# GLA intra-chunk levels: the key-side decay products move from the vector engine to GPSIMD

A Trainium2 kernel in raw Bass, reviewed for correctness before it was run.

## The reference

~~~python
import math
import jax, jax.numpy as jnp
from jax import lax
import numpy as np
D_MODEL = 1024
BATCH = 1
SEQ = 512
DEPTH = 1
DEC_BATCH = 8
DEC_SEQ = 8
PAST_LEN = 4096
PAGE_SIZE = 128
EPS = 1e-6
D_FF = ((8 * D_MODEL // 3 + 127) // 128) * 128
GLA_WIDTH = D_MODEL // 2
GLA_HEADS = 4
GLA_DV = GLA_WIDTH // GLA_HEADS
GLA_DK = GLA_DV // 2
GLA_QK_WIDTH = GLA_HEADS * GLA_DK
GLA_GATE_RANK = 16
GLA_TAU = 16.0
GLA_CHUNK = 16
S5_WIDTH = D_MODEL - GLA_WIDTH
S5_P = 16
S5_GROUPS = S5_WIDTH // S5_P
S5_N = 64
S5_DT_MIN = 0.001
S5_DT_MAX = 0.1
MIX_WIDTH = GLA_WIDTH + S5_WIDTH
CROSS_HEADS = 4
CROSS_DH = D_MODEL // CROSS_HEADS
MEM_LEN = 256
IN_SIZES = (GLA_QK_WIDTH, GLA_QK_WIDTH, GLA_WIDTH, GLA_GATE_RANK, GLA_WIDTH, S5_WIDTH)
IN_WIDTH = sum(IN_SIZES)
SPLIT_POINTS = tuple(int(s) for s in np.cumsum(IN_SIZES)[:-1])
kernel_name = "hymba_gla_s5_macaron_decode_step"
def rms_norm(x, g):
    xf = x.astype(jnp.float32)
    y = xf * lax.rsqrt(jnp.mean(xf * xf, axis=-1, keepdims=True) + EPS)
    return (y * g.astype(jnp.float32)).astype(x.dtype)
def swiglu(x, w_gu, w_down):
    g, u = jnp.split(x @ w_gu, 2, axis=-1)
    return (jax.nn.silu(g) * u) @ w_down
def gla_recurrence(q, k, v, log_a, s0):
    bsz, t, h, _ = q.shape
    dv = v.shape[-1]
    n_chunks = -(-t // GLA_CHUNK)
    pad = n_chunks * GLA_CHUNK - t
    def to_chunks(a):
        a = jnp.pad(a, ((0, 0), (0, pad), (0, 0), (0, 0)))
        return a.reshape(bsz, n_chunks, GLA_CHUNK, h, a.shape[-1]).transpose(1, 0, 3, 2, 4)
    qc, kc, vc, lc = to_chunks(q), to_chunks(k), to_chunks(v), to_chunks(log_a)
    bc = jnp.cumsum(lc, axis=3)
    causal = jnp.tril(jnp.ones((GLA_CHUNK, GLA_CHUNK), dtype=bool))[:, :, None]
    def step(s, inp):
        qi, ki, vi, bi = inp
        o_inter = jnp.einsum('bhtd,bhde->bhte', qi * jnp.exp(bi), s)
        rel = bi[:, :, :, None, :] - bi[:, :, None, :, :]
        decay = jnp.exp(jnp.where(causal, rel, -jnp.inf))
        scores = jnp.einsum('bhtd,bhsd,bhtsd->bhts', qi, ki, decay)
        o_intra = jnp.einsum('bhts,bhse->bhte', scores, vi)
        b_last = bi[:, :, -1:, :]
        s_new = jnp.exp(b_last[:, :, 0, :])[..., None] * s + jnp.einsum(
            'bhsd,bhse->bhde', ki * jnp.exp(b_last - bi), vi)
        return s_new, o_inter + o_intra
    s_final, o = lax.scan(step, s0, (qc, kc, vc, bc))
    o = o.transpose(1, 0, 3, 2, 4).reshape(bsz, n_chunks * GLA_CHUNK, h, dv)[:, :t]
    return o, s_final
def s5_discretise(lambda_re, lambda_im, log_dt, b_re, b_im):
    lr = lambda_re.astype(jnp.float32)
    li = lambda_im.astype(jnp.float32)
    dt = jnp.exp(log_dt.astype(jnp.float32))[:, None]
    mag = jnp.exp(dt * lr)
    ab_re = mag * jnp.cos(dt * li)
    ab_im = mag * jnp.sin(dt * li)
    den = lr * lr + li * li
    coef_re = ((ab_re - 1.0) * lr + ab_im * li) / den
    coef_im = (ab_im * lr - (ab_re - 1.0) * li) / den
    br = b_re.astype(jnp.float32)
    bi = b_im.astype(jnp.float32)
    bb_re = coef_re[..., None] * br - coef_im[..., None] * bi
    bb_im = coef_re[..., None] * bi + coef_im[..., None] * br
    return ab_re, ab_im, bb_re, bb_im
def complex_affine_combine(e1, e2):
    a1r, a1i, b1r, b1i = e1
    a2r, a2i, b2r, b2i = e2
    return (a2r * a1r - a2i * a1i,
            a2r * a1i + a2i * a1r,
            a2r * b1r - a2i * b1i + b2r,
            a2r * b1i + a2i * b1r + b2i)
def s5_mixer(u, x0_re, x0_im, lambda_re, lambda_im, log_dt, b_re, b_im, c_re, c_im, d_skip, w_glu, b_glu):
    ab_re, ab_im, bb_re, bb_im = s5_discretise(lambda_re, lambda_im, log_dt, b_re, b_im)
    bu_re = jnp.einsum('btgp,gnp->btgn', u, bb_re)
    bu_im = jnp.einsum('btgp,gnp->btgn', u, bb_im)
    first_re = bu_re[:, :1] + (ab_re * x0_re - ab_im * x0_im)[:, None]
    first_im = bu_im[:, :1] + (ab_re * x0_im + ab_im * x0_re)[:, None]
    bu_re = jnp.concatenate([first_re, bu_re[:, 1:]], axis=1)
    bu_im = jnp.concatenate([first_im, bu_im[:, 1:]], axis=1)
    a_re = jnp.broadcast_to(ab_re, bu_re.shape)
    a_im = jnp.broadcast_to(ab_im, bu_im.shape)
    _, _, xr, xi = lax.associative_scan(complex_affine_combine, (a_re, a_im, bu_re, bu_im), axis=1)
    y = (jnp.einsum('btgn,gpn->btgp', xr, c_re.astype(jnp.float32))
         - jnp.einsum('btgn,gpn->btgp', xi, c_im.astype(jnp.float32))
         + d_skip.astype(jnp.float32) * u)
    z = jax.nn.gelu(y)
    out = z * jax.nn.sigmoid(jnp.einsum('btgp,gpq->btgq', z, w_glu.astype(jnp.float32))
                             + b_glu.astype(jnp.float32))
    return out, xr[:, -1], xi[:, -1]
def memory_kv(mem, g_mem, w_ckv):
    bsz = mem.shape[0]
    k, v = jnp.split(rms_norm(mem, g_mem) @ w_ckv, 2, axis=-1)
    return (k.reshape(bsz, MEM_LEN, CROSS_HEADS, CROSS_DH),
            v.reshape(bsz, MEM_LEN, CROSS_HEADS, CROSS_DH))
def cross_attend(xn, mem_k, mem_v, w_cq, w_co):
    bsz, t, _ = xn.shape
    q = (xn @ w_cq).reshape(bsz, t, CROSS_HEADS, CROSS_DH)
    s = jnp.einsum('bthd,bmhd->bhtm', q, mem_k).astype(jnp.float32) * (CROSS_DH ** -0.5)
    p = jax.nn.softmax(s, axis=-1).astype(mem_v.dtype)
    o = jnp.einsum('bhtm,bmhd->bthd', p, mem_v).reshape(bsz, t, D_MODEL)
    return o @ w_co
def trunk_layer(x, s_gla0, s5_re0, s5_im0, mem_k, mem_v, w):
    bsz, t, _ = x.shape
    f32 = jnp.float32
    h = x + 0.5 * swiglu(rms_norm(x, w['g_ffn1']), w['w_ffn1_gu'], w['w_ffn1_down'])
    u = rms_norm(h, w['g_mix'])
    q, k, v, zg, r, us5 = jnp.split(u @ w['w_in'], SPLIT_POINTS, axis=-1)
    q = q.reshape(bsz, t, GLA_HEADS, GLA_DK).astype(f32) * (GLA_DK ** -0.5)
    k = k.reshape(bsz, t, GLA_HEADS, GLA_DK).astype(f32)
    v = v.reshape(bsz, t, GLA_HEADS, GLA_DV).astype(f32)
    log_a = jax.nn.log_sigmoid(zg.astype(f32) @ w['w_gla_gate'].astype(f32)
                               + w['b_gla_gate'].astype(f32)) / GLA_TAU
    log_a = log_a.reshape(bsz, t, GLA_HEADS, GLA_DK)
    o, s_gla = gla_recurrence(q, k, v, log_a, s_gla0.astype(f32))
    o = rms_norm(o, w['g_gla_out']) * jax.nn.silu(r.reshape(bsz, t, GLA_HEADS, GLA_DV).astype(f32))
    o_s5, s5_re, s5_im = s5_mixer(
        us5.reshape(bsz, t, S5_GROUPS, S5_P).astype(f32), s5_re0.astype(f32), s5_im0.astype(f32),
        w['s5_lambda_re'], w['s5_lambda_im'], w['s5_log_dt'], w['s5_b_re'], w['s5_b_im'],
        w['s5_c_re'], w['s5_c_im'], w['s5_d'], w['s5_w_glu'], w['s5_b_glu'])
    mix = jnp.concatenate([o.reshape(bsz, t, GLA_WIDTH), o_s5.reshape(bsz, t, S5_WIDTH)], axis=-1)
    h = h + mix.astype(x.dtype) @ w['w_out']
    h = h + cross_attend(rms_norm(h, w['g_cross']), mem_k, mem_v, w['w_cq'], w['w_co'])
    h = h + 0.5 * swiglu(rms_norm(h, w['g_ffn2']), w['w_ffn2_gu'], w['w_ffn2_down'])
    return h, s_gla, s5_re, s5_im
def setup_inputs(seed: int = 0) -> dict:
    key = jax.random.key(seed)
    ks = iter(jax.random.split(key, 48))
    f32 = jnp.float32
    def nrm(shape, scale):
        return jax.random.normal(next(ks), shape, f32) * scale
    def gain(shape):
        return jnp.ones(shape, f32) + nrm(shape, 0.02)
    L = DEPTH
    inp = {}
    inp['x_prompt'] = nrm((BATCH, SEQ, D_MODEL), 1.0)
    inp['x_sample'] = nrm((DEC_BATCH, DEC_SEQ, D_MODEL), 1.0)
    inp['state_gla'] = nrm((L, DEC_BATCH, GLA_HEADS, GLA_DK, GLA_DV), 1.0)
    inp['state_s5_re'] = nrm((L, DEC_BATCH, S5_GROUPS, S5_N), 0.1)
    inp['state_s5_im'] = nrm((L, DEC_BATCH, S5_GROUPS, S5_N), 0.1)
    inp['cache_mem_k'] = nrm((L, DEC_BATCH, MEM_LEN, CROSS_HEADS, CROSS_DH), 1.0)
    inp['cache_mem_v'] = nrm((L, DEC_BATCH, MEM_LEN, CROSS_HEADS, CROSS_DH), 1.0)
    inp['mem_prompt'] = nrm((BATCH, MEM_LEN, D_MODEL), 1.0)
    inp['g_ffn1'] = gain((L, D_MODEL))
    inp['w_ffn1_gu'] = nrm((L, D_MODEL, 2 * D_FF), D_MODEL ** -0.5)
    inp['w_ffn1_down'] = nrm((L, D_FF, D_MODEL), D_FF ** -0.5)
    inp['g_mix'] = gain((L, D_MODEL))
    inp['w_in'] = nrm((L, D_MODEL, IN_WIDTH), D_MODEL ** -0.5)
    inp['w_gla_gate'] = nrm((L, GLA_GATE_RANK, GLA_QK_WIDTH), GLA_GATE_RANK ** -0.5)
    inp['b_gla_gate'] = nrm((L, GLA_QK_WIDTH), 0.1)
    inp['g_gla_out'] = gain((L, GLA_DV))
    inp['s5_lambda_re'] = -0.5 + nrm((L, S5_GROUPS, S5_N), 0.01)
    inp['s5_lambda_im'] = (math.pi * jnp.broadcast_to(jnp.arange(S5_N, dtype=f32), (L, S5_GROUPS, S5_N))
                           + nrm((L, S5_GROUPS, S5_N), 0.01))
    inp['s5_log_dt'] = jax.random.uniform(next(ks), (L, S5_GROUPS), f32,
                                          math.log(S5_DT_MIN), math.log(S5_DT_MAX))
    inp['s5_b_re'] = nrm((L, S5_GROUPS, S5_N, S5_P), (2.0 * S5_P) ** -0.5)
    inp['s5_b_im'] = nrm((L, S5_GROUPS, S5_N, S5_P), (2.0 * S5_P) ** -0.5)
    inp['s5_c_re'] = nrm((L, S5_GROUPS, S5_P, S5_N), (2.0 * S5_N) ** -0.5)
    inp['s5_c_im'] = nrm((L, S5_GROUPS, S5_P, S5_N), (2.0 * S5_N) ** -0.5)
    inp['s5_d'] = nrm((L, S5_GROUPS, S5_P), 1.0)
    inp['s5_w_glu'] = nrm((L, S5_GROUPS, S5_P, S5_P), S5_P ** -0.5)
    inp['s5_b_glu'] = nrm((L, S5_GROUPS, S5_P), 0.1)
    inp['w_out'] = nrm((L, MIX_WIDTH, D_MODEL), MIX_WIDTH ** -0.5)
    inp['g_cross'] = gain((L, D_MODEL))
    inp['g_mem'] = gain((L, D_MODEL))
    inp['w_cq'] = nrm((L, D_MODEL, D_MODEL), D_MODEL ** -0.5)
    inp['w_ckv'] = nrm((L, D_MODEL, 2 * D_MODEL), D_MODEL ** -0.5)
    inp['w_co'] = nrm((L, D_MODEL, D_MODEL), D_MODEL ** -0.5)
    inp['g_ffn2'] = gain((L, D_MODEL))
    inp['w_ffn2_gu'] = nrm((L, D_MODEL, 2 * D_FF), D_MODEL ** -0.5)
    inp['w_ffn2_down'] = nrm((L, D_FF, D_MODEL), D_FF ** -0.5)
    inp['g_final'] = gain((D_MODEL,))
    return inp
def reference(x_prompt, x_sample, state_gla, state_s5_re, state_s5_im, cache_mem_k, cache_mem_v,
              mem_prompt, g_ffn1, w_ffn1_gu, w_ffn1_down, g_mix, w_in, w_gla_gate, b_gla_gate,
              g_gla_out, s5_lambda_re, s5_lambda_im, s5_log_dt, s5_b_re, s5_b_im, s5_c_re, s5_c_im,
              s5_d, s5_w_glu, s5_b_glu, w_out, g_cross, g_mem, w_cq, w_ckv, w_co, g_ffn2,
              w_ffn2_gu, w_ffn2_down, g_final):
    bp = x_prompt.shape[0]
    f32 = jnp.float32
    hp, hs = x_prompt, x_sample
    gla_p, re_p, im_p, mk_p, mv_p = [], [], [], [], []
    gla_s, re_s, im_s = [], [], []
    for l in range(DEPTH):
        w = {
            'g_ffn1': g_ffn1[l], 'w_ffn1_gu': w_ffn1_gu[l], 'w_ffn1_down': w_ffn1_down[l],
            'g_mix': g_mix[l], 'w_in': w_in[l], 'w_gla_gate': w_gla_gate[l], 'b_gla_gate': b_gla_gate[l],
            'g_gla_out': g_gla_out[l], 's5_lambda_re': s5_lambda_re[l], 's5_lambda_im': s5_lambda_im[l],
            's5_log_dt': s5_log_dt[l], 's5_b_re': s5_b_re[l], 's5_b_im': s5_b_im[l],
            's5_c_re': s5_c_re[l], 's5_c_im': s5_c_im[l], 's5_d': s5_d[l], 's5_w_glu': s5_w_glu[l],
            's5_b_glu': s5_b_glu[l], 'w_out': w_out[l], 'g_cross': g_cross[l], 'w_cq': w_cq[l],
            'w_co': w_co[l], 'g_ffn2': g_ffn2[l], 'w_ffn2_gu': w_ffn2_gu[l], 'w_ffn2_down': w_ffn2_down[l],
        }
        mk, mv = memory_kv(mem_prompt, g_mem[l], w_ckv[l])
        hp, sg, sr, si = trunk_layer(
            hp,
            jnp.zeros((bp, GLA_HEADS, GLA_DK, GLA_DV), f32),
            jnp.zeros((bp, S5_GROUPS, S5_N), f32),
            jnp.zeros((bp, S5_GROUPS, S5_N), f32),
            mk, mv, w)
        gla_p.append(sg); re_p.append(sr); im_p.append(si); mk_p.append(mk); mv_p.append(mv)
        hs, sg, sr, si = trunk_layer(hs, state_gla[l], state_s5_re[l], state_s5_im[l],
                                     cache_mem_k[l], cache_mem_v[l], w)
        gla_s.append(sg); re_s.append(sr); im_s.append(si)
    y_prompt = rms_norm(hp, g_final)
    y_sample = rms_norm(hs, g_final)
    return (y_prompt, y_sample,
            jnp.stack(gla_p), jnp.stack(re_p), jnp.stack(im_p), jnp.stack(mk_p), jnp.stack(mv_p),
            jnp.stack(gla_s), jnp.stack(re_s), jnp.stack(im_s))
_drawn_inputs = setup_inputs
def setup_inputs(seed=0):
    import zlib
    import numpy as np
    out = dict(_drawn_inputs(seed))
    spreads = {}
    factors = {'g_ffn1': 5.317,
     'g_gla_out': 36.258,
     's5_lambda_re': 63.246,
     's5_c_re': 28.823,
     's5_c_im': 27.763,
     's5_b_glu': 89.583,
     'g_cross': 31.514,
     'g_mem': 7.47,
     'g_ffn2': 7.599,
     'g_final': 25.48,
     's5_w_glu': 3.209}
    for name, (base, spread) in spreads.items():
        noise = np.random.default_rng([zlib.crc32(name.encode()), seed]).standard_normal(out[name].shape)
        drawn = base * np.exp(spread * noise) if base else spread * noise
        out[name] = __import__('jax').numpy.asarray(drawn.astype(out[name].dtype))
    for name, factor in factors.items():
        out[name] = (out[name] * factor).astype(out[name].dtype)
    return out
~~~

## The kernel before

This version passed the check below.

Parts that the change does not touch are left out, as marked.

~~~python
import math
from contextlib import ExitStack
import concourse.bass as bass
from concourse import mybir
F32 = mybir.dt.float32
F32R = mybir.dt.float32r
I32 = mybir.dt.int32
ALU = mybir.AluOpType
ACT = mybir.ActivationFunctionType
AX = mybir.AxisListType.X
P = 128
D = 1024
KD = D // P
TP, NB, BT = 512, 8, 8
TS = NB * BT
T = TP + TS
TH = T // 2
NT = (T + P - 1) // P
F = 2816
FT = F // P
FGROUPS = (8, 8, 6)
EPS = 1e-6
H, DK, DV, RANK = 4, 64, 128, 16
TAU = 16.0
CH = 64
LEVELS = (1, 2, 4, 8, 16, 32)
NCH = TP // CH
G, N5, P5 = 32, 64, 16
L5 = 8
C5P = TP // L5
C5 = T // L5
M = 256
CD = 256
TWO_PI = 6.283185307179586
PI_A, PI_B = 6.28125, 0.0019350051879882812
PI_C = TWO_PI - PI_A - PI_B
LN2_HI, LN2_LO = 0.693359375, -2.12194440054690581e-4
ROUND = 12582912.0
MW = 10752
C_ID, C_SCAN, C_MASK, C_CHUNK, C_BATCH = 0, P, P + T, P + T + 7 * CH, P + T + 7 * CH + C5P
C_END = C_BATCH + NB
G_FFN1, G_MIX, G_CROSS, G_FFN2, G_FINAL, G_MEM = range(6)
def hymba_kernel(nc, A, O, consts):
    with ExitStack() as ctx:
        def sb(name, shape, dt=F32):
            return ctx.enter_context(nc.sbuf_tensor(name, shape, dt))
        def alias(name, floats):
            with nc.sbuf_tensor(name, [P, floats], F32) as t:
                return t
        sems = {}
        def S(name):
            if name not in sems:
                sems[name] = ctx.enter_context(nc.semaphore(name))
# ... lines 54 to 76 left out
        R = sb("R", [P, T])
# ... lines 78 to 80 left out
        AR = sb("AR", [P, 16 * T + MW])
        PR = AR[:, 0:16 * T].rearrange("p (f t) -> p f t", t=T)
        MM = AR[:, 16 * T:16 * T + MW]
# ... lines 84 to 93 left out
        PS = ctx.enter_context(nc.psum_tensor("PS", [P, 8, 512], F32))
# ... lines 95 to 105 left out
        EB, KE, QE = view(MM, 0, 2, T), view(Hs, 1152, 2, T), view(MM, 3456, 2, T)
        ke_rel = QE
        E = (view(MM, 1152, 2, T), view(Hs, 4608, 2, T))
        GG = (view(MM, 2304, 2, T), view(Hs, 0, 2, T))
# ... lines 110 to 121 left out
        QM = view(MM, 9168, 2, NB, TS)
# ... lines 123 to 127 left out
        CA = view(MM, 0, G, L5 + 1, P5)
# ... lines 129 to 135 left out
        TT = view(Hs, 4096, G, P)
# ... lines 137 to 143 left out
        WT = view(AR, 5120, G, L5, P5)
# ... lines 145 to 151 left out
        SF = Xs[:, 2304:6400]
        UT = SF[0:C5, :].rearrange("p (g s q) -> p g s q", g=G, s=L5)
# ... lines 154 to 156 left out
        SG = Xs[:, 6400:8704]
        XS = view(SG, 0, G, C5)
# ... lines 159 to 166 left out
        KVT = view(MM, 0, 16, M)
        KVN = view(MM, 4096, 2, 2 * D)
# ... lines 169 to 171 left out
        msq = view(MM, 6144, D)
        qT = PR[:, 0:8, :]
        PT = view(AR, 8 * T, H, 2, TP)
        KB = [view(Xs, 4096, 2, D), view(Xs, 6144, 2, D), view(MM, 0, 2, D), view(MM, 2048, 2, D)]
        KBT = view(MM, 8192, KD, M)
# ... lines 177 to 180 left out
        PTz = view(MM, 4096, 2, H, NB, 4 * BT)
        yy = PR[:, 0:8, :]
        YB = (4, 6, 0, 4, 6)
        yo = view(MM, 0, NT, D)
# ... lines 185 to 191 left out
        def ffn(which):
            f0 = 0
            for i, nf in enumerate(FGROUPS):
                add("gu", A[f"w_ffn{which}_gu"], 2 * nf, KD, 0, (f0 * P, F + f0 * P, P), f0=f0 + (which - 1) * FT)
                add("down", A[f"w_ffn{which}_down"], KD, nf, f0 * P, (0, P, 2 * P),
                    norm=(1 if which == 1 else 4) if i == 2 else None, half=True)
                f0 += nf
        ffn(1)
# ... lines 200 to 224 left out
        y_out = S("y_out")
        def level_count(r):
            return 3 * r if r <= 4 else 12 + 2 * (r - 4)
        block = ctx.enter_context(nc.Block())
        class Mark:
# ... lines 230 to 238 left out
        def _(e):
# ... lines 240 to 242 left out
            def parameters(i):
                with nc.allow_non_contiguous_dma(reason="16-column rows of w_in, small parameters"):
# ... lines 245 to 256 left out
                    if i == 4:
                        e.dma_start(dd, A["s5_d"][0].rearrange("g p -> p g")).then_inc(S("d_s5"), 16)
                        for a, nm in enumerate(("state_s5_re", "state_s5_im")):
                            part = A[nm][0].rearrange("(j b) g n -> (b g) j n", j=2)
                            e.dma_start(x0n[:, :, 64 * a:64 * a + 64], part).then_inc(S("x0n_in"), 16)
# ... lines 262 to 294 left out
            for n in range(2 * NB):
# ... lines 296 to 299 left out
                elif n < 4 + NB:
                    e.wait_ge(S("kbt_mm"), 2 * (n - 4) + 2)
                else:
                    e.wait_ge(S("pvs_mm"), n - 4 - NB + 1)
                kv_src = A["cache_mem_k" if n < NB else "cache_mem_v"][0, n % NB]
                e.dma_start(KB[n % 4], kv_src.rearrange("(j p) h d -> p j (h d)", p=P)).then_inc(kb_in[n % 4], 16)
            for n in range(groups[W_O]["n0"] + 4, len(blocks)):
                load(n)
            for n, j in enumerate((0, 1, 2, 3, 4)):
                w = min(P, T - j * P)
                e.wait_ge(S("yo_a" if j % 2 else "yo_d"), j // 2 + 1)
                dst = O["y_p"][0, j * P:(j + 1) * P, :] if j < 4 else O["y_s"].rearrange("b t d -> (b t) d")
                e.dma_start(dst, yo[0:w, j, :]).then_inc(y_out, 16)
            e.wait_ge(y_out, 16 * NT)
        @block.gpsimd
        def _(e):
# ... lines 316 to 332 left out
            TTT, TSC = e.tensor_tensor, e.tensor_scalar
# ... lines 334 to 421 left out
                        gg = slice(g, g + 8)
                        tv = view(AR, 0, 8, n, P5)
                        def over_j(t):
                            return t[:, gg, None, :].broadcast_to([P, 8, n, P5])
                        def over_q(t):
                            return t[:, gg, :][:, :, :, None].broadcast_to([P, 8, n, P5])
                        mul(out[:, gg], over_j(U), over_q(p_r))
                        mul(tv, over_j(V), over_q(p_i))
                        own(TTT(out[:, gg], out[:, gg], tv, ALU.add))
                    e.sem_inc(S(name), 1)
                a8r, a8i = one_col(pr, 8), one_col(pi, 8)
                t8 = view(prep, 0, NB, G)
                mul(s1, x0, a8r[:, None, :].broadcast_to([P, NB, G]))
                mul(t8, x0s, a8i[:, None, :].broadcast_to([P, NB, G]))
                own(TTT(s1[0:64], s1[0:64], t8[0:64], ALU.subtract))
                own(TTT(s1[64:128], s1[64:128], t8[64:128], ALU.add))
                def double():
                    times(t0, t1, cs, sn, cs, sn, t2, dr)
                    mul(t2, t0, t0)
                    mul(dr, t1, t1)
                    own(TTT(t2, t2, dr, ALU.add))
                    own(TSC(t2, t2, -0.5, 1.5, ALU.mult, ALU.add))
                    mul(cs, t0, t2)
                    mul(sn, t1, t2)
                for _ in range(3):
                    double()
                own(e.memset(tc[:, :, 0:1], 1.0))
                own(e.memset(sg[:, :, 0:1], 0.0))
                for w in (1, 2, 4, 8, 16, 32):
                    times(tc[:, :, w:2 * w], sg[:, :, w:2 * w], tc[:, :, 0:w], sg[:, :, 0:w], wide(cs, w), wide(sn, w),
                          view(AR, 0, G, w), view(AR, 2048, G, w))
                    if w < 32:
                        double()
                own(TSC(sg[64:128], sg[64:128], -1.0, None, ALU.mult))
                e.sem_inc(S("tables_ok"), 1)
            sums(0)
            s5_parameters()
            sums(1)
            e.wait_ge(mm_done, groups[W_IN]["n0"] + 2)
            e.memset(TT, 0.0).then_inc(S("tt_zero"), 1)
            e.wait_ge(mm_done, groups[W_OUT]["n0"] + 2)
            e.memset(wglu, 0.0).then_inc(S("tt_zero"), 1)
            e.wait_ge(S("cst_in"), 48)
            mark(TTT(keep5, sm[:, 4, :][:, :, None].broadcast_to([P, G, C5P]),
                chunk_keep[:, None, :].broadcast_to([P, G, C5P]), ALU.mult), "keep_ok")
            e.wait_ge(ps_free, groups[W_OUT]["n0"] + 2)
            mark(TSC(PR[:, 0:2, :], PR[:, 0:2, :], DK ** -0.5, None, ALU.mult), "q_ok")
            e.wait_ge(S("scan_ok"), 1)
            mark(e.memset(XS[:, :, 0:1], 0.0), "xs_ends")
            mark(e.tensor_copy(XS[:, :, C5P:C5], x0.rearrange("p b g -> p g b")), "xs_ends")
            e.wait_ge(S("xs_ok"), 2)
            e.memset(SCp, 0.0).then_inc(S("sc_zero"), 1)
            e.memset(SCs, 0.0).then_inc(S("sc_zero"), 1)
            e.wait_ge(S("s1_mm"), 1)
            e.memset(QM, 0.0).then_inc(S("sc_zero"), 1)
            sums(2)
            e.wait_ge(mm_done, groups[W_O]["n0"] + 2)
            mark(e.memset(qz, 0.0), "qz_own")
            e.wait_ge(ps_free, groups[W_O]["n0"] + 2)
            for c in range(4):
                e.tensor_copy(qz[:, :, c::4, BT * c:BT * c + BT],
                              qT[:, :, TP:T].rearrange("p f (b t) -> p f b t", b=NB)[:, :, c::4, :]).then_inc(S("qz_ok"), 1)
            e.wait_ge(S("pv_mm"), 8)
            e.wait_ge(kv_out, 64)
            e.memset(PTz, 0.0).then_inc(S("ptz_zero"), 1)
            sums(3)
            sums(4)
        @block.tensor
        def _(e):
            mark = Mark(e)
            def mm(out, lhsT, rhs, start=True, stop=True, **kw):
                return e.matmul(out, lhsT, rhs, start=start, stop=stop, **kw)
            def dense(n, par, K, xa, xb, width=TH, parts=2, ready=None, first_k=0, inside=None, each=None):
                e.wait_ge(w_lo, n + 3)
                e.wait_ge(ps_free, n + 1)
                last = None
                for i in range(K):
                    k = (first_k + i) % K
                    if ready:
                        e.wait_ge(ready[0], ready[1] + i + 1)
                    for wi, (w, x) in enumerate(((wh, xa), (wh, xb), (wl, xa))):
                        for j in range(parts):
                            last = mm(bank(2 * par + j, width), w[:, par, k * P:(k + 1) * P],
                                      x[:, k, j * width:(j + 1) * width],
                                      start=(i == 0 and wi == 0), stop=(i == K - 1 and wi == 2))
                    if inside and i == inside[1]:
                        inside[0]()
                    if each:
                        each(i)
                last.then_inc(mm_done, 1)
            def dense_group(gi, xa, xb, ready=None, in_first=None, **kw):
                g = groups[gi]
                first = 0
                if ready or in_first:
                    first = 1
                    if gi == 0:
                        dense(0, 0, KD, xa, xb, ready=ready, each=turn_next)
                        dense(1, 1, KD, xa, xb, inside=(in_first, 1))
                    else:
                        dense(g["n0"], 0, g["K"], xa, xb, ready=ready, inside=in_first and (in_first, KD - 3), **kw)
                        dense(g["n0"] + 1, 1, g["K"], xa, xb, **kw)
                for i in range(2 * first, g["n"]):
                    dense(g["n0"] + i, i % 2, g["K"], xa, xb, **kw)
            def mean_squares(src, mean, b):
                mm(bank(b, 512), mean[:], src[:, 0:512])
                return mm(bank(b + 1, T - 512), mean[:], src[:, 512:T])
            def rms(m):
                e.wait_ge(acc_ready, 8 * (m + 1))
                mean_squares(acc, mean_d, 4).then_inc(ss, 1)
            e.wait_ge(S("mem_in"), 16)
            e.wait_ge(s_const, 5)
# ... lines 533 to 580 left out
            def ffn_pe(first, m):
                done = groups[first]["f0"]
                for i, nf in enumerate(FGROUPS):
                    if i == 0:
                        dense_group(first, xh, xl, ready=(x_lo, 8 * m), in_first=lambda: rms(m))
                    else:
                        dense_group(first + 2 * i, xh, xl)
                    if first == 0 and i == 0:
# ... lines 589 to 602 left out
            for s in range(L5):
                if s >= 2:
                    e.wait_ge(S("ut_ok"), s - 1)
                for j in range(4):
                    last = e.transpose(bank(s % 2, P, at=j * P, rows=C5), PR[:, 12 + j, s::L5], ident)
                last.then_inc(S("ut_mm"), 1)
            e.wait_ge(S("ut_ok"), L5)
# ... lines 610 to 654 left out
            for j in range(NT):
                if j >= 2:
                    e.wait_ge(S("vtok_ok"), j - 1)
                for hd in range(H):
                    if j < 4:
                        last = e.transpose(bank(j % 2, P, at=hd * P), PR[:, 4 + hd, j * P:(j + 1) * P], ident)
                    else:
                        a = (hd % 2) * TS
                        last = mm(PS[a:a + TS, j % 2, hd // 2 * P:(hd // 2 + 1) * P], PR[:, 4 + hd, TP:T], ident)
                last.then_inc(S("vtok_mm"), 1)
            e.wait_ge(S("y_g"), 16)
# ... lines 666 to 683 left out
            def level(r):
                if r:
                    e.wait_ge(S("lev_g"), 2 * r)
                    kk = qq = GG[(r - 1) % 2]
                else:
                    e.wait_ge(S("q_ok"), 1)
                    kk, qq = PR[:, 2:4, :], PR[:, 0:2, :]
                if r:
                    e.wait_ge(S("lev_ok"), level_count(r - 1) + 2)
                for f in range(2):
                    for c in range(NCH):
                        for hd, a in heads(f):
# ... lines 696 to 698 left out
                            if f == 1 and c == NCH - 1:
                                last.then_inc(S("lev_mm"), 1)
                if r <= 3:
                    if r:
                        e.wait_ge(S("lev_ok"), level_count(r - 1) + 3)
                    for f in range(2):
                        for hd, a in heads(f):
                            last = mm(PS[a:a + TS, 6, f * CH:(f + 1) * CH], kk[a:a + DK, f, TP:T], qq[a:a + DK, f, TP:T])
                    last.then_inc(S("lev_mm"), 1)
            def turn_k():
                e.wait_ge(S("ke_ok"), 1)
                e.wait_ge(S("sig_ok"), 4)
                for j in range(NT):
                    if j >= 2:
                        e.wait_ge(S("ktok_ok"), j - 1)
                    for f in range(2):
                        if j < 4:
                            last = e.transpose(bank(7 - 4 * (j % 2), P, at=f * P), KE[:, f, j * P:(j + 1) * P], ident)
                        else:
                            for hd, a in heads(f):
                                last = mm(PS[a:a + TS, 7, f * DK:(f + 1) * DK], KE[a:a + DK, f, TP:T],
                                                   ident[a:a + DK, a:a + DK])
                    last.then_inc(S("ktok_mm"), 1)
# ... lines 722 to 738 left out
            for r in range(3, 7):
                level(r)
            e.wait_ge(S("lev_ok"), level_count(7))
            e.wait_ge(S("st_ok"), 2 * NCH)
            for j in range(4):
# ... lines 744 to 777 left out
            last.then_inc(S("ot_mm"), 1)
            for i, B in enumerate((0, 2, 1, 3)):
                e.wait_ge(S("on_ok"), 2 + i)
                for q in range(4):
# ... lines 782 to 785 left out
            for i in range(g["n"]):
                dense(g["n0"] + i, i % 2, KD, yh, yl, ready=(S("mix_ok"), 0) if i == 0 else None, first_k=4)
                if i == 0:
                    e.wait_ge(S("kem_ok"), 1)
# ... lines 790 to 834 left out
            for f in range(8):
                if f >= 2:
                    e.wait_ge(S("pv_lo"), f - 1)
                for j in range(2):
                    last = mm(bank(4 + f % 2, TP), KVN[:, j, D + f * P:D + (f + 1) * P], PT[:, f // 2, j, :],
                              start=j == 0, stop=j == 1)
                last.then_inc(S("pv_mm"), 1)
# ... lines 842 to 911 left out
            for j in range(3, NT):
                e.wait_ge(S("yo_d" if j == 3 else "yo_a"), 1)
                turn_out(j, 0, KD).then_inc(S("y_tr"), 1)
        @block.scalar
        def _(e):
            mark = Mark(e)
            def conv(n):
                if n >= len(blocks):
                    return
                K = blocks[n][0]["K"]
# ... lines 922 to 948 left out
            def ffn(gi, m):
                for i in range(len(FGROUPS)):
                    g, d = groups[gi + 2 * i], groups[gi + 2 * i + 1]
                    def hidden(i, n, par, g=g):
                        if par == 0:
                            e.wait_ge(g_scaled, i + (g["f0"] + 1))
                            e.activation(act[:], gs[:], ACT.Silu).then_inc(g_act, 1)
                        else:
                            e.wait_ge(hid, i + (g["f0"] + 1))
                            e.activation(chunk(yh, i), us[:], ACT.Copy).then_inc(hid_hi, 1)
                    def down(i, n, par, d=d):
                        if d["norm"] is not None:
                            e.wait_ge(ps_free, n + 3)
                            norm_in(d["norm"], i, par)
                    group(gi + 2 * i, hidden, hook=(lambda: rms(m)) if i == 0 else None)
                    group(gi + 2 * i + 1, down)
            def nothing(i, n, par):
                pass
            for i, name in enumerate(("g_ffn1", "g_mix", "g_cross", "g_ffn2", "g_final", "g_mem")):
                g = A[name] if name == "g_final" else A[name][0]
                e.dma_start(gnat[KD * i:KD * i + KD, :], g.rearrange("(k p) -> k p", p=P)).then_inc(s_load, 16)
            e.wait_ge(S("prep_in"), 1)
# ... lines 971 to 1014 left out
            def decay(lv):
                TL = T if LEVELS[lv] <= 4 else TP
                e.wait_ge(S("rel_ok"), 2 * lv + 2)
                e.activation(E[lv % 2][:, :, 0:TL], E[lv % 2][:, :, 0:TL], ACT.Exp, scale=1.0 / TAU).then_inc(S("e_ok"), 1)
            e.wait_ge(S("ke_rel"), 2)
            e.activation(ke_rel, ke_rel, ACT.Exp, scale=1.0 / TAU).then_inc(S("ke_exp"), 1)
# ... lines 1021 to 1031 left out
            e.wait_ge(S("s1o_ok"), 1)
            for a, nm in enumerate(("re", "im")):
                for j in range(2):
                    e.dma_start(O[f"s5_{nm}_s"][0].rearrange("(j b) g n -> j (b g) n", j=2)[j],
# ... lines 1036 to 1040 left out
            for j in range(NT):
                w = 2 * P if j < 4 else P
                e.wait_ge(S("ktok_mm"), j + 1)
                e.activation(ktok[:, j, 0:w], bank(7 - 4 * (j % 2), w), ACT.Copy).then_inc(S("ktok_ok"), 1)
            for lv in range(2, len(LEVELS)):
                decay(lv)
            e.wait_ge(S("vtok_mm"), NT)
            e.wait_ge(S("ktok_ok"), NT)
# ... lines 1049 to 1054 left out
            for hd in range(H):
                e.activation(PR[:, 8 + hd, :], PR[:, 8 + hd, :], ACT.Silu).then_inc(S("rs_ok"), 1)
            for i, B in enumerate((4, 0, 2, 1, 3)):
                part = slice(4 * B, min(4 * B + 4, 18))
                e.wait_ge(S("o_sb"), i + 1)
# ... lines 1060 to 1094 left out
            for j in range(2):
                for a, nm in enumerate(("mem_k", "mem_v")):
                    e.dma_start(O[nm][0, 0, j * P:(j + 1) * P].rearrange("m h d -> m (h d)"),
                                KVN[:, j, a * D:(a + 1) * D]).then_inc(kv_out, 16)
# ... lines 1099 to 1112 left out
            for f in range(8):
                e.wait_ge(S("pv_mm"), f + 1)
                e.activation(yh[:, f, 0:TP], bank(4 + f % 2, TP), ACT.Copy).then_inc(S("pv_hi"), 1)
            e.wait_ge(kv_out, 64)
            for b in range(NB):
# ... lines 1118 to 1124 left out
            for c in range(2):
                e.wait_ge(S("ost_mm"), c + 1)
                e.activation(yh[:, :, TP + 32 * c:TP + 32 * c + 32].rearrange("p (h f) t -> p f h t", f=2),
                             bank(2 + c, 2, H, 32), ACT.Copy).then_inc(S("pvs_hi"), 1)
            def norm3(i, n, par):
# ... lines 1130 to 1143 left out
        def _(e):
            mark = Mark(e)
            TTT, TSC, STT, CP = e.tensor_tensor, e.tensor_scalar, e.scalar_tensor_tensor, e.tensor_copy
            def own(ins):
                mark(ins, "dve_own")
            def conv(n):
                if n >= len(blocks):
                    return
                K = blocks[n][0]["K"]
# ... lines 1153 to 1190 left out
            def down(g):
                def body(i, n, par):
                    k = i * 2 + par
                    hk = chunk(h, k)
                    STT(two(hk), halves(2 * par), 0.5 if g["half"] else 1.0, two(hk), ALU.mult, ALU.add).then_inc(ps_free, 1)
                return body
            def normed(g):
                def after(i, n, par):
                    e.wait_ge(ps_free, n + 3)
                    norm_in(g["norm"], i, par)
                return after if g["norm"] is not None else None
            def down_group(gi, hook=None):
                group(gi, down(groups[gi]), hook=hook, after=normed(groups[gi]))
            def ffn(gi, m):
                for i in range(len(FGROUPS)):
                    g = groups[gi + 2 * i]
                    def hidden(i, n, par, g=g):
                        if par == 0:
                            TTT(two(gs[:]), halves(0), two(R[:]), ALU.mult).then_inc(g_scaled, 1)
                            e.wait_ge(g_scaled, i + (g["f0"] + 1))
                            e.sem_inc(ps_free, 1)
                        else:
                            TTT(two(us[:]), halves(2), two(R[:]), ALU.mult).then_inc(ps_free, 1)
                            e.wait_ge(ps_free, n + 3)
                            e.wait_ge(g_act, i + (g["f0"] + 1))
                            TTT(us[:], us[:], act[:], ALU.mult).then_inc(hid, 1)
                    def hidden_low(i, n, par, g=g):
                        if par:
                            e.wait_ge(hid, i + (g["f0"] + 1))
                            e.wait_ge(hid_hi, i + (g["f0"] + 1))
                            TTT(chunk(yl, i), us[:], chunk(yh, i).bitcast(F32), ALU.subtract).then_inc(hid_lo, 1)
                    group(gi + 2 * i, hidden, hook=(lambda: rms(m)) if i == 0 else None, after=hidden_low)
                    if gi == 0 and i == 0:
                        s5_turned()
# ... lines 1225 to 1266 left out
            def proj(f0, scales):
                def body(i, n, par):
                    f = i * 2 + (f0 + par)
                    TTT(two(chunk(PR, f)), halves(2 * par), two(R[:]), ALU.mult).then_inc(ps_free, 1)
                return body
            group(W_IN, proj(0, True), hook=lambda: rms(1))
# ... lines 1273 to 1281 left out
                n = min(G, 7 * r + 7) - 7 * r
                e.wait_ge(S("u2_mm"), r + 1)
                mark(CP(u2[:, 7 * r:7 * r + n, :], bank(2 + r % 2, n, C5)), "u2_ok")
            e.wait_ge(S("z_mm"), 1)
            for i in range(2):
                mark(TSC(two(zb[:, i, :]), halves(2 * i), bgate[:, i:i + 1], None, ALU.add), "z_sb")
            for r in range(5):
                n = min(G, 7 * r + 7) - 7 * r
                gg = slice(7 * r, 7 * r + n)
                if r == 2:
                    e.wait_ge(S("ln_ok"), 1)
                    own(STT(zt, zb, 0.0, zt, ALU.min, ALU.subtract))
                    for i in range(2):
                        own(e.tensor_tensor_scan(zb[:, i, :], scan_keep, zt[:, i, :], 0.0, ALU.mult, ALU.add))
                e.wait_ge(S("d_mm"), r + 1)
                d, dw = bank(4 + 2 * (r % 2), n, C5), bank(5 + 2 * (r % 2), n, C5)
                tw = view(zin_tmp, 0, n, C5P)
                own(TTT(zin[:, gg, :], d[:, :, 0:C5P], tc[:, gg, :], ALU.mult))
                own(TTT(tw, dw[:, :, 0:C5P], sg[:, gg, :], ALU.mult))
                own(TTT(zin[:, gg, :], zin[:, gg, :], tw, ALU.add))
                mark(TTT(s1[:, :, gg].rearrange("p b g -> p g b"), d[:, :, C5P:C5], s1[:, :, gg].rearrange("p b g -> p g b"), ALU.add), "d_ok")
            fl = "p g c -> p (g c)"
            e.wait_ge(S("keep_ok"), 1)
            mark(e.tensor_tensor_scan(zz.rearrange(fl), keep5.rearrange(fl), zin.rearrange(fl), 0.0, ALU.mult, ALU.add), "scan_ok")
            for half in range(2):
                gg = slice(16 * half, 16 * half + 16)
                own(CP(zin[64:128, gg], zz[0:64, gg]))
                e.wait_ge(S("swap_a"), half + 1)
                own(TTT(zin[:, gg], zin[:, gg], sg[:, gg], ALU.mult))
                own(TTT(zz[:, gg], zz[:, gg], tc[:, gg], ALU.mult))
                mark(TTT(XS[:, gg, 1:C5P], zz[:, gg, 0:C5P - 1], zin[:, gg, 0:C5P - 1], ALU.subtract), "xs_ok")
            own(TTT(sm[:, 14, :], one_col(zz, C5P - 1), one_col(zin, C5P - 1), ALU.subtract))
            e.sem_inc(S("s1_ok"), 1)
            q, k_ = PR[:, 0:2, :], PR[:, 2:4, :]
            def blocks_of(t, size, TL):
                return t[:, :, 0:TL].rearrange("p a (n s) -> p a n s", s=size)
            def to_end(t0, t1, size):
                n = (t1 - t0) // size
                bb = zb[:, :, t0:t1].rearrange("p a (n s) -> p a n s", s=size)
                return TTT(ke_rel[:, :, t0:t1].rearrange("p a (n s) -> p a n s", s=size),
                           bb[:, :, :, size - 1:size].broadcast_to([P, 2, n, size]), bb, ALU.subtract)
            def level_rel(lv):
                hs, TL = LEVELS[lv], T if LEVELS[lv] <= 4 else TP
                if lv >= 2:
                    e.wait_ge(S("lev_g"), 2 * lv - 2)
                bb, rel = blocks_of(zb, 2 * hs, TL), blocks_of(E[lv % 2], 2 * hs, TL)
                ref = bb[:, :, :, hs - 1:hs].broadcast_to([P, 2, TL // (2 * hs), hs])
                TTT(rel[:, :, :, 0:hs], ref, bb[:, :, :, 0:hs], ALU.subtract).then_inc(S("rel_ok"), 1)
                TTT(rel[:, :, :, hs:], bb[:, :, :, hs:], ref, ALU.subtract).then_inc(S("rel_ok"), 1)
            def level_factors(lv):
                hs, TL = LEVELS[lv], T if LEVELS[lv] <= 4 else TP
                e.wait_ge(S("e_ok"), lv + 1)
                if lv >= 2:
                    e.wait_ge(S("lev_mm"), level_count(lv))
                dst, dec = blocks_of(GG[lv % 2], 2 * hs, TL), blocks_of(E[lv % 2], 2 * hs, TL)
                TTT(dst[:, :, :, 0:hs], blocks_of(k_, 2 * hs, TL)[:, :, :, 0:hs], dec[:, :, :, 0:hs], ALU.mult).then_inc(S("lev_g"), 1)
                TTT(dst[:, :, :, hs:], blocks_of(q, 2 * hs, TL)[:, :, :, hs:], dec[:, :, :, hs:], ALU.mult).then_inc(S("lev_g"), 1)
            def take(r):
                for hh in range(2):
                    if r:
                        e.wait_ge(S("lev_ok"), level_count(r - 1) + hh + 1)
                    e.wait_ge(S("lev_mm"), level_count(r) + hh + 1)
                    e.copy_predicated(SCp[:, hh::2], level_mask[:, r, :][:, None, None, :].broadcast_to([P, 2, 4, CH]),
                                      bank(4 + hh, 2, 4, CH)).then_inc(S("lev_ok"), 1)
                if r <= 3:
                    if r:
                        e.wait_ge(S("lev_ok"), level_count(r - 1) + 3)
                    e.wait_ge(S("lev_mm"), level_count(r) + 3)
                    e.copy_predicated(SCs, level_mask[:, r, :][:, None, :].broadcast_to([P, 2, CH]),
                                      bank(6, 2, CH)).then_inc(S("lev_ok"), 1)
            e.wait_ge(S("y_mm"), 8)
            to_end(0, TP, CH).then_inc(S("ke_rel"), 1)
            to_end(TP, T, BT).then_inc(S("ke_rel"), 1)
            level_rel(0)
            level_rel(1)
            e.wait_ge(S("s1_mm"), 1)
            own(CP(s1o[:, 0:2, :], bank(2, 2, P)))
            mark(CP(s1o[0:G, 2, :], bank(2, P, at=2 * P, rows=G)), "s1o_ok")
            for j in range(NT):
                w = H * DV if j < 4 else 2 * DV
                e.wait_ge(S("vtok_mm"), j + 1)
                CP(vtok[:, j, 0:w], bank(j % 2, w)).then_inc(S("vtok_ok"), 1)
            for j in range(L5):
                e.wait_ge(S("zt_mm"), j + 1)
                mark(CP(zT[:, :, j::L5], bank(4 + j % 2, 4, C5)), "zt_ok")
            e.wait_ge(S("ke_exp"), 1)
            e.wait_ge(S("q_ok"), 1)
            TTT(KE, k_, ke_rel, ALU.mult).then_inc(S("ke_ok"), 1)
            for f in range(4):
                e.wait_ge(S("sig_ok"), f + 1)
                mark(TTT(sog, zT[:, f, :], sig, ALU.mult), "so_ok")
                if f == 0:
                    level_factors(0)
                if f == 1:
                    level_rel(2)
                if f == 2:
                    level_factors(1)
                if f == 3:
                    level_rel(3)
                e.wait_ge(S("mix_hi"), 1 + f)
                mark(TTT(yl[:, 4 + f, :], sog, yh[:, 4 + f, :].bitcast(F32), ALU.subtract), "mix_ok")
            e.wait_ge(S("eb_ok"), 1)
            e.wait_ge(S("sc_zero"), 3)
            def chunk_states(f):
                e.wait_ge(S("kv_mm"), f + 1)
                for c in range(NCH):
                    part = PS[:, 2 + c % 2, (c // 2) * DV:(c // 2 + 1) * DV]
                    if c == 0:
                        ins = CP(Sall[:, f, 1, :], part)
                    else:
                        e.wait_ge(S("st_ok"), NCH * f + c)
                        ins = STT(Sall[:, f, c + 1, :], Sall[:, f, c, :], EB[:, f, c * CH + CH - 1:c * CH + CH], part, ALU.mult, ALU.add)
                    ins.then_inc(S("st_ok"), 1)
            for r in range(7):
                take(r)
                if 2 <= r + 1 < len(LEVELS):
                    level_factors(r + 1)
                if r + 3 < len(LEVELS) and r >= 1:
                    level_rel(r + 3)
                if r in (1, 2):
                    chunk_states(r - 1)
                if r == 4:
# ... lines 1404 to 1406 left out
                    for f in range(2):
                        diagonal = QM[:, f, :, :].rearrange("p b t -> p (b t)")
                        last = CP(bass.AP(diagonal.tensor, diagonal.offset, [diagonal.ap[0], [TS + BT, NB], [1, BT]]),
                                  QE[:, f, TP:T].rearrange("p (b t) -> p b t", b=NB))
                    last.then_inc(S("qe_ok"), 1)
            def part_of(B):
                return slice(4 * B, min(4 * B + 4, 18))
            for i, B in enumerate((4, 0, 2, 1, 3)):
                e.wait_ge(S("o_mm"), (1, 2, 3, 4, 5)[i])
                n = part_of(B).stop - part_of(B).start
                CP(o_tok[:, part_of(B), :], bank(2 if B == 4 else 4 + B, n, DV)).then_inc(S("o_sb"), 1)
            for i, B in enumerate((4, 0, 2, 1, 3)):
                e.wait_ge(S("osq_ok"), i + 1)
                own(e.tensor_reduce(oss[:, part_of(B)], osq[:, part_of(B), :], AX, ALU.add))
# ... lines 1421 to 1427 left out
            e.wait_ge(S("ot_mm"), 1)
            STT(og[:, :, TP:T], bank(3, H, TS), ggla[:, 0:1], PR[:, 8:12, TP:T], ALU.mult, ALU.mult).then_inc(S("og_ok"), 1)
            def split_mix(hd):
                e.wait_ge(S("mix_hi"), 5 + hd)
                TTT(yl[:, hd, :], og[:, hd, :], yh[:, hd, :].bitcast(F32), ALU.subtract).then_inc(S("mix_ok"), 1)
            e.wait_ge(S("ot_mm"), 2)
            for hd in range(H):
                STT(og[:, hd, 0:TP], bank(4 + hd, TP), ggla[:, 0:1], PR[:, 8 + hd, 0:TP], ALU.mult, ALU.mult).then_inc(S("og_ok"), 1)
                if hd:
                    split_mix(hd - 1)
            split_mix(H - 1)
            def sample_states(k):
                e.wait_ge(S("kvs_mm"), 1)
                f, b0 = k // 2, (k % 2) * 4
                for b in range(b0, b0 + 4):
                    t1 = TP + b * BT + BT - 1
                    STT(Snew[:, f, b, :], S0[:, f, b, :], EB[:, f, t1:t1 + 1],
                        PS[:, 4 + 2 * f + b // 4, (b % 4) * DV:(b % 4 + 1) * DV], ALU.mult, ALU.add).then_inc(S("snew_ok"), 1)
# ... lines 1446 to 1485 left out
            for f in range(8):
                e.wait_ge(S("pv_hi"), f + 1)
                mark(TTT(yl[:, f, 0:TP], bank(4 + f % 2, TP), yh[:, f, 0:TP].bitcast(F32), ALU.subtract), "pv_lo")
            def decode_max(c):
                e.wait_ge(S("ssm_mm"), 8 * (c + 1))
# ... lines 1491 to 1518 left out
            for c in range(2):
                e.wait_ge(S("pvs_hi"), c + 1)
                tt = slice(TP + 32 * c, TP + 32 * c + 32)
                mark(TTT(yl[:, :, tt].rearrange("p (h f) t -> p f h t", f=2), bank(2 + c, 2, H, 32),
                         yh[:, :, tt].bitcast(F32).rearrange("p (h f) t -> p f h t", f=2), ALU.subtract), "pvs_lo")
# ... lines 1524 to 1531 left out
_INS = ["x_prompt", "x_sample", "state_gla", "state_s5_re", "state_s5_im", "cache_mem_k", "cache_mem_v", "mem_prompt",
# ... lines 1533 to 1535 left out
_OUTS = [("y_p", (1, TP, D)), ("y_s", (NB, BT, D)), ("gla_p", (1, 1, H, DK, DV)), ("s5_re_p", (1, 1, G, N5)),
         ("s5_im_p", (1, 1, G, N5)), ("mem_k", (1, 1, M, H, CD)), ("mem_v", (1, 1, M, H, CD)),
         ("gla_s", (1, NB, H, DK, DV)), ("s5_re_s", (1, NB, G, N5)), ("s5_im_s", (1, NB, G, N5))]
def constants():
# ... lines 1540 to 1542 left out
    t = np.arange(T)
    c[:, C_SCAN:C_SCAN + T] = np.where(t < TP, t % CH, t % BT) != 0
    s, u = np.arange(P)[:, None] % CH, np.arange(CH)[None, :]
    levels = [s == u] + [(s // (2 * n) == u // (2 * n)) & (s % (2 * n) < n) & (u % (2 * n) >= n) for n in LEVELS]
    c[:, C_MASK:C_MASK + 7 * CH] = np.concatenate(levels, axis=1)
    c[:, C_CHUNK:C_CHUNK + C5P] = np.arange(C5P) != 0
    c[:, C_BATCH:C_BATCH + NB] = np.arange(P)[:, None] // BT == np.arange(NB)[None, :]
    return c
def kernel(**inputs):
# ... lines 1552 to 1557 left out
    for name in _INS:
        a = _np.ascontiguousarray(inputs[name])
        arrays[f"in_{name}"] = a
        A[name] = nc.dram_tensor(f"in_{name}", a.shape, _mybir.dt.from_np(a.dtype), kind="ExternalInput").ap()
    c = constants()
    arrays["in_constants"] = c
    consts = nc.dram_tensor("in_constants", c.shape, _mybir.dt.float32, kind="ExternalInput").ap()
    for name, shape in _OUTS:
        O[name] = nc.dram_tensor(f"out_{name}", shape, _mybir.dt.float32, kind="ExternalOutput").ap()
# ... lines 1567 to 1570 left out
~~~

## The change

Each of the six decay levels builds a factor tile `GG`, with keys times decay in the first half of every block and queries times decay in the second. The vector engine is heavily loaded in this stretch, so the change gives the key half to GPSIMD, which is otherwise waiting for the next norm. GPSIMD repeats the vector engine's waits for the decay exponentials and for reuse of `GG`. Both engines increment `lev_g`, so each level still adds two and the consumers' wait values stay as they were.

~~~diff
--- before.py
+++ after.py
@@ -473,8 +473,16 @@
             e.memset(SCp, 0.0).then_inc(S("sc_zero"), 1)
             e.memset(SCs, 0.0).then_inc(S("sc_zero"), 1)
             e.wait_ge(S("s1_mm"), 1)
             e.memset(QM, 0.0).then_inc(S("sc_zero"), 1)
+            for lv, hs in enumerate(LEVELS):
+                TL = T if hs <= 4 else TP
+                e.wait_ge(S("e_ok"), lv + 1)
+                if lv >= 2:
+                    e.wait_ge(S("lev_mm"), level_count(lv))
+                dst, k_, dec = (t[:, :, 0:TL].rearrange("p a (n s) -> p a n s", s=2 * hs)[:, :, :, 0:hs]
+                                for t in (GG[lv % 2], PR[:, 2:4, :], E[lv % 2]))
+                TTT(dst, k_, dec, ALU.mult).then_inc(S("lev_g"), 1)
             sums(2)
             e.wait_ge(mm_done, groups[W_O]["n0"] + 2)
             mark(e.memset(qz, 0.0), "qz_own")
             e.wait_ge(ps_free, groups[W_O]["n0"] + 2)
@@ -1333,9 +1341,8 @@
                 e.wait_ge(S("e_ok"), lv + 1)
                 if lv >= 2:
                     e.wait_ge(S("lev_mm"), level_count(lv))
                 dst, dec = blocks_of(GG[lv % 2], 2 * hs, TL), blocks_of(E[lv % 2], 2 * hs, TL)
-                TTT(dst[:, :, :, 0:hs], blocks_of(k_, 2 * hs, TL)[:, :, :, 0:hs], dec[:, :, :, 0:hs], ALU.mult).then_inc(S("lev_g"), 1)
                 TTT(dst[:, :, :, hs:], blocks_of(q, 2 * hs, TL)[:, :, :, hs:], dec[:, :, :, hs:], ALU.mult).then_inc(S("lev_g"), 1)
             def take(r):
                 for hh in range(2):
                     if r:
~~~

## The check

The check is the build for the chip, then a run in the instruction-level simulator with its race detector on. The run must end, and the outputs must be finite and agree with the reference within bounds. The ways it can end:

A. it passes
B. a data race: two accesses to the same memory (SBUF, PSUM or DRAM) that nothing orders, a PSUM bank conflict among them
C. a semaphore race: a wait that different increments can meet, or an increment or clear that is not ordered with a wait and can change what the wait sees
D. deadlock or hang: instructions wait on each other for ever, whether the build finds the cycle, the simulator stops, or the run times out
E. NaN or inf turns up in an output or on the way
F. wrong values: finite, but they differ from the reference by more than the check allows
G. a read of memory that was never written or still holds another tile's data, or an access out of bounds
H. the build refuses the kernel: no space, an operand or instruction that the hardware rules do not allow, or a check of the builder such as low-precision accumulation
I. the chip stops the program with an error

## The review, before the run

**Semaphore `lev_g` (highest risk).** Before the change, both increments of a level came from the vector engine in program order. `lev_g >= 2*r` therefore meant exactly that levels 0..r-1 were complete.

Now GPSIMD adds one per level (count g) and the vector engine adds one per level (count v). Nothing orders the two streams. The consumers are unchanged: `e.wait_ge(S("lev_g"), 2 * r)` on the tensor engine, and `e.wait_ge(S("lev_g"), 2 * lv - 2)` in `level_rel`.

Levels 0 and 1 on GPSIMD wait only for `e_ok` 1 and 2. The vector engine reaches `level_factors(0)` later, after the `vtok` copies, the `zt` copies, `KE` and the first `sig_ok`. So `lev_g` can reach 2 with g=2, v=0, or with g=1, v=1. The same wait value is reached by different increments.

**Do other waits repair the meaning?** Mostly they do.
- Query half: before its matmuls, `level(r)` also waits `lev_ok >= level_count(r-1)+2`. The second copy of `take(r-1)` follows the vector half of factor r-1 in vector order, so that half is covered.
- Key half, early levels: `level_rel(2)` runs with v at most 1, so g is at least 1. `level_rel(3)` needs 4 with v at most 2, so g is at least 2. `level_rel(4)` and `level_rel(5)` likewise force g to at least 3 and 4.
- Key half, level 5: this is not repaired. `level(5)` waits for 10 and reads factor 4. After `take(4)` the vector engine can finish `level_factors(5)`, which needs `lev_mm` 14 and not `level(5)`, so v=6. Then g=4 meets the wait with GPSIMD's factor 4 unfinished, and the matmul could read that half of `GG[0]` too early.
- Level 6 waits for all twelve increments and is exact.

In practice GPSIMD's factor 4 becomes ready at `lev_mm` 12, before the vector engine's factor 5, so values would probably be right. The proof of order is still missing. Elsewhere the shown code gives each producing engine its own semaphore (`yo_a` and `yo_d`, `xs_ends` and `xs_ok`).

**Reuse of `E`.** `level_rel(2)` overwrites `E[0]`, which GPSIMD now reads too. The count forces g to at least 1, but only by arithmetic on the mixed semaphore. With g ahead, the wait by its count alone would no longer cover the vector engine's own earlier read.

**Reuse of `GG`.** For lv >= 2, GPSIMD waits `lev_mm >= level_count(lv)`. That covers level lv-1, the reader of factor lv-2. `lev_mm` has one producer, so this is safe.

**First writes of `GG`.** `GG[0]` is MM 2304..3456, inside the old `CA` range 0..4608. `e_ok` follows `rel_ok`, which follows `y_mm >= 8`, so S5 output work is done. `GG[1]` is Hs 0..1152. The old writer came after every `zt_mm` and `sig_ok` 3, while GPSIMD waits only for `e_ok` 2. The earlier tenant of that range is in left-out lines, so some data-race risk remains.

**Deadlock.** GPSIMD stays in the loop until `lev_mm` 14 and `e_ok` 6. The three `sc_zero` memsets come before it. `sums(2)` and the `qz` work come after, and no level visibly needs them. `level_rel(2)` needs GPSIMD level 0, which needs only `e_ok` 1. No cycle found. Total `lev_g` is still 12.

**Inputs.** Keys `PR[:, 2:4, :]` are complete: GPSIMD has already waited `ps_free >= groups[W_OUT]["n0"] + 2`. `E` is ordered by `e_ok`.

**Shapes and legality.** T=576 divides by 2, 4 and 8, and TP=512 by 16, 32 and 64. The slices match the removed line. All operands are fp32 in SBUF. The Trainium skill's GPSIMD reference forbids PSUM operands, and none is used.

**Numerics.** The product is unchanged, over the same elements.

Least trust: the shared `lev_g`, met first by `level(1)` on the tensor engine and by `level_rel(2)`. A detector that checks which increments satisfy a wait should object there, before any matmul reads bad data.

Chances: A 0.15, B 0.18, C 0.61, D 0.02, E 0.01, F 0.01, G 0.01, H 0.01, I 0.00.

Forecast: C.

## The result

The version failed with a semaphore race.

~~~text
SemaphoreRace: Pool (I-1205) increments semaphore 160:lev_g from 6 to 7 and is not ordered after DVE (I-14076)'s wait for it >= 6, which can be met by DVE (I-14074) (incremented it to 6) and also by this update: on hardware the wait may pass after either.
~~~

## The repair

A later version passed the same check. Against the failing version:

~~~diff
--- before.py
+++ after.py
@@ -475,19 +475,19 @@
             e.wait_ge(S("s1_mm"), 1)
             e.memset(QM, 0.0).then_inc(S("sc_zero"), 1)
             for lv, hs in enumerate(LEVELS):
                 TL = T if hs <= 4 else TP
                 e.wait_ge(S("e_ok"), lv + 1)
                 if lv >= 2:
                     e.wait_ge(S("lev_mm"), level_count(lv))
                 dst, k_, dec = (t[:, :, 0:TL].rearrange("p a (n s) -> p a n s", s=2 * hs)[:, :, :, 0:hs]
                                 for t in (GG[lv % 2], PR[:, 2:4, :], E[lv % 2]))
-                TTT(dst, k_, dec, ALU.mult).then_inc(S("lev_g"), 1)
+                TTT(dst, k_, dec, ALU.mult).then_inc(S("lev_k"), 1)
             sums(2)
             e.wait_ge(mm_done, groups[W_O]["n0"] + 2)
             mark(e.memset(qz, 0.0), "qz_own")
             e.wait_ge(ps_free, groups[W_O]["n0"] + 2)
             for c in range(4):
                 e.tensor_copy(qz[:, :, c::4, BT * c:BT * c + BT],
                               qT[:, :, TP:T].rearrange("p f (b t) -> p f b t", b=NB)[:, :, c::4, :]).then_inc(S("qz_ok"), 1)
             e.wait_ge(S("pv_mm"), 8)
             e.wait_ge(kv_out, 64)
@@ -685,19 +685,20 @@
                 if f >= 2:
                     e.wait_ge(S("sig_ok"), f - 1)
                 for j in range(2):
                     last = mm(bank(2 * (f % 2) + j, TH), wglu[:, f, :], zT[:, f, j * TH:(j + 1) * TH])
                 last.then_inc(S("glu_mm"), 1)
             def heads(f):
                 return ((2 * f, 0), (2 * f + 1, DK))
             def level(r):
                 if r:
-                    e.wait_ge(S("lev_g"), 2 * r)
+                    e.wait_ge(S("lev_g"), r)
+                    e.wait_ge(S("lev_k"), r)
                     kk = qq = GG[(r - 1) % 2]
                 else:
                     e.wait_ge(S("q_ok"), 1)
                     kk, qq = PR[:, 2:4, :], PR[:, 0:2, :]
                 if r:
                     e.wait_ge(S("lev_ok"), level_count(r - 1) + 2)
                 for f in range(2):
                     for c in range(NCH):
                         for hd, a in heads(f):
@@ -1325,19 +1326,20 @@
                 return t[:, :, 0:TL].rearrange("p a (n s) -> p a n s", s=size)
             def to_end(t0, t1, size):
                 n = (t1 - t0) // size
                 bb = zb[:, :, t0:t1].rearrange("p a (n s) -> p a n s", s=size)
                 return TTT(ke_rel[:, :, t0:t1].rearrange("p a (n s) -> p a n s", s=size),
                            bb[:, :, :, size - 1:size].broadcast_to([P, 2, n, size]), bb, ALU.subtract)
             def level_rel(lv):
                 hs, TL = LEVELS[lv], T if LEVELS[lv] <= 4 else TP
                 if lv >= 2:
-                    e.wait_ge(S("lev_g"), 2 * lv - 2)
+                    e.wait_ge(S("lev_g"), lv - 1)
+                    e.wait_ge(S("lev_k"), lv - 1)
                 bb, rel = blocks_of(zb, 2 * hs, TL), blocks_of(E[lv % 2], 2 * hs, TL)
                 ref = bb[:, :, :, hs - 1:hs].broadcast_to([P, 2, TL // (2 * hs), hs])
                 TTT(rel[:, :, :, 0:hs], ref, bb[:, :, :, 0:hs], ALU.subtract).then_inc(S("rel_ok"), 1)
                 TTT(rel[:, :, :, hs:], bb[:, :, :, hs:], ref, ALU.subtract).then_inc(S("rel_ok"), 1)
             def level_factors(lv):
                 hs, TL = LEVELS[lv], T if LEVELS[lv] <= 4 else TP
                 e.wait_ge(S("e_ok"), lv + 1)
                 if lv >= 2:
                     e.wait_ge(S("lev_mm"), level_count(lv))
~~~

## Which parts matter

Each of these was run through the same check:

- only the part of the repair at lines 484 to 484 (from `TTT(dst, k_, dec, ALU.mult).then_inc(S("lev_g"), 1)`) of the failing version: deadlocked ("DeadlockException: Deadlock detected! / simulate(): machine quiescent with 41 timeline(s) still parked — deadlock: /   core 0 I-1201: parked on SemWait { wait: SyncWait { sync_type: semaphore, id: 159, ant_name: Some("e_ok"), wait_mode: sem_ge_imm, wait_value: Some(3), wait_reg: None }, receive_overhead_ns: 8 }")
- only the part of the repair at lines 694 to 694 (from `e.wait_ge(S("lev_g"), 2 * r)`) of the failing version: deadlocked ("DeadlockException: Deadlock detected! / simulate(): machine quiescent with 9 timeline(s) still parked — deadlock: /   core 0 I-1202: parked on SemWait { wait: SyncWait { sync_type: semaphore, id: 161, ant_name: Some("lev_mm"), wait_mode: sem_ge_imm, wait_value: Some(6), wait_reg: None }, receive_overhead_ns: 35 }")
- only the part of the repair at lines 1334 to 1334 (from `e.wait_ge(S("lev_g"), 2 * lv - 2)`) of the failing version: deadlocked ("DeadlockException: Deadlock detected! / simulate(): machine quiescent with 41 timeline(s) still parked — deadlock: /   core 0 I-1201: parked on SemWait { wait: SyncWait { sync_type: semaphore, id: 159, ant_name: Some("e_ok"), wait_mode: sem_ge_imm, wait_value: Some(3), wait_reg: None }, receive_overhead_ns: 8 }")
- the repair without its part at lines 484 to 484 (from `TTT(dst, k_, dec, ALU.mult).then_inc(S("lev_g"), 1)`) of the failing version: deadlocked ("DeadlockException: Deadlock detected! / simulate(): machine quiescent with 41 timeline(s) still parked — deadlock: /   core 0 I-1201: parked on SemWait { wait: SyncWait { sync_type: semaphore, id: 159, ant_name: Some("e_ok"), wait_mode: sem_ge_imm, wait_value: Some(3), wait_reg: None }, receive_overhead_ns: 8 }")
- the repair without its part at lines 694 to 694 (from `e.wait_ge(S("lev_g"), 2 * r)`) of the failing version: deadlocked ("DeadlockException: Deadlock detected! / simulate(): machine quiescent with 8 timeline(s) still parked — deadlock: /   core 0 I-1205: parked on SemWait { wait: SyncWait { sync_type: semaphore, id: 161, ant_name: Some("lev_mm"), wait_mode: sem_ge_imm, wait_value: Some(9), wait_reg: None }, receive_overhead_ns: 35 }")
- the repair without its part at lines 1334 to 1334 (from `e.wait_ge(S("lev_g"), 2 * lv - 2)`) of the failing version: deadlocked ("DeadlockException: Deadlock detected! / simulate(): machine quiescent with 41 timeline(s) still parked — deadlock: /   core 0 I-1201: parked on SemWait { wait: SyncWait { sync_type: semaphore, id: 159, ant_name: Some("e_ok"), wait_mode: sem_ge_imm, wait_value: Some(3), wait_reg: None }, receive_overhead_ns: 8 }")

## Why

**The fault.** The change makes two engines feed one counter. GPSIMD's `TTT(dst, k_, dec, ALU.mult).then_inc(S("lev_g"), 1)` and the vector engine's remaining query-half product both raise `lev_g`. The waits still count the sum: `e.wait_ge(S("lev_g"), 2 * r)` on the tensor engine and `e.wait_ge(S("lev_g"), 2 * lv - 2)` in `level_rel`. Where different increments can make up a waited value, a sum of two unordered streams does not say which products are done.

**The message.** Let v be the vector engine's count and g GPSIMD's.
- In `level_rel`, 2*lv - 2 = 6 gives lv = 4. That call runs in trip r = 1 of the take loop, straight after `level_factors(2)`.
- `level_factors(2)` is the vector engine's third increment, so a total of 6 means v = 3 and g = 3. The increment from 6 to 7 is then g = 4, which is GPSIMD's trip lv = 3.
- That trip waits for `e_ok` 4, which follows `level_rel(3)`, and for `lev_mm` 9, which follows `level(2)`. `level(2)` needs `take(1)`. The vector work behind both waits, `level_rel(3)` and `take(1)`, comes before `level_rel(4)` in vector order, so nothing shown places the increment after the wait.
- The value 6 can therefore be v = 3, g = 3 or v = 2, g = 4. This agrees with the tool's message.

**Earlier waits in `level_rel`.** GPSIMD's trip 2 needs `e_ok` 3, which `level_rel(2)` itself leads to. It also needs `lev_mm` 6, which needs `level(1)` and so `take(0)`, after `level_rel(3)`. GPSIMD's third increment is thus ordered behind both of those waits. At `level_rel(3)` this leaves 4 as v = 2, g = 2. At `level_rel(2)` the vector engine has already waited for its own `mix_ok` 1, raised after `level_factors(0)`, so the value 2 needs v = 1, g = 1.

**The repair.** GPSIMD gets `lev_k`. Consumers wait for `lev_g` and `lev_k` separately, with `r` in `level` and `lv - 1` in `level_rel`. Each counter has one producer in program order, so each value names one set of finished products. This is a cure: `level(5)` could formerly pass 10 with v = 6, g = 4, while GPSIMD's factor 4 was unfinished. It now needs `lev_k` 5.

**The part runs.** All three parts are needed together, because each incomplete set deadlocks on the new counts.
- Line 484 alone, or the repair without 1334: `lev_g` now counts the vector engine only. `level_factors(0)` gives 1, then `level_rel(2)` waits for 2. The next increment, in `level_factors(1)`, stands later in the same engine's code. `e_ok` 3 never comes, and GPSIMD parks there.
- Line 1334 alone, or the repair without 484: `level_rel(2)` waits for `lev_k` 1, which nothing raises. GPSIMD parks on `e_ok` 3 again.
- Line 694 alone: `level(1)` waits for `lev_k` 1, which nothing raises. `lev_mm` stays at 3, and GPSIMD parks on 6.
- The repair without 694: `level(1)` passes with v = 2, but `level(2)` waits for 4. The vector engine reaches 3 in `level_factors(2)`. Its fourth increment stands after `take(2)`, which waits for `level(2)`'s matmuls. `lev_mm` stays at 6, and GPSIMD parks on 9.

The parked waits printed fit these accounts, though each message prints only one of several parked timelines. The repair leaves GPSIMD's arithmetic, operands and other waits as they were, so those are not the cause.

**Not settled.** The calls of `level(0)` to `level(2)` are in left-out lines, so which tensor-engine waits the detector would also refuse is not shown. The part runs show that the three edits belong together; they do not test a repair of one wait only.

## On a chip

At the reported wait the early pass mainly loses cover for the vector engine's own read of `E[0]` by `level_factors(2)`, before `level_rel(4)` overwrites it on the same in-order engine, so harm there is doubtful. By the code, `level(5)` could read GPSIMD's half of `GG[0]` unfinished and give wrong values without an error, but only if GPSIMD falls far behind. This rests on the code; no chip run is shown.

## The review in hindsight

The review was right, and the deciding step was "The same wait value is reached by different increments", reached by splitting `lev_g` into g and v. Its count for `level(5)` (v = 6, g = 4) also shows that the repair orders something real.

Its flaw is the place: "met first by `level(1)` on the tensor engine and by `level_rel(2)`". The tool reported `level_rel(4)`. The split that the review gave for 2 is no second way to meet the wait in `level_rel(2)`, since the vector engine has by then waited for its own `mix_ok` 1, raised after `level_factors(0)`. What the review left out is which GPSIMD increment can still arrive unordered with the later waits.

The gates in the loop answer that for trips 2 and 3 and the waits in `level_rel`. Trip 2 needs `e_ok` 3 and `lev_mm` 6, so it lies behind `level_rel(2)` and `level_rel(3)`. Trip 3 needs `e_ok` 4 and `lev_mm` 9, neither of which lies behind `level_rel(4)`. Its remark on `E[0]`, that with g ahead the wait no longer covers the vector engine's own read, describes the reported wait once moved from level 2 to level 4.

## What to carry to other kernels

When work moves to another engine, do not let both engines raise one semaphore whose waits count the sum, where different increments can make up a waited value, even if the totals still agree. For each wait, write the value as a sum of per-engine counts and look for a second split that nothing excludes. Give each producer its own semaphore, and change every increment and every wait together: each partial change run here deadlocked.
